# A change to a kernel

A Trainium2 kernel in raw Bass. Each change is traced through the code before it is run; then its result is given, and at the end why.

## The inputs

From the reference program:

~~~python
D_MODEL = 1024
BATCH = 1
SEQ = 512
DEPTH = 2
DEC_BATCH = 1
DEC_SEQ = 256
PAST_LEN = 128
RMS_EPS = 1e-6
HEAD_DIM = 64
NEG_INF = -1e30
A_PATTERNS = ((128, 1), (512, 4), (2048, 16))
A_GROUPS = 3
A_HEADS_PER_GROUP = 4
A_HEADS = A_GROUPS * A_HEADS_PER_GROUP
A_BLOCK = 64
A_IN = 3 * A_HEADS * HEAD_DIM
A_OUT = A_HEADS_PER_GROUP * HEAD_DIM
T5_BUCKETS = 32
T5_MAX_DISTANCE = 1024
B_HEADS = 12
B_Q_RANK = 384
B_KV_RANK = 256
B_NOPE = 64
B_ROPE = 32
B_V = 64
B_IN = B_Q_RANK + B_KV_RANK + B_ROPE
B_OUT = B_HEADS * B_V
B_QBLOCK = 128
ROPE_THETA = 10000.0
EVEN_IN = A_IN + B_IN
EVEN_OUT = A_OUT + B_OUT
GRID_W = 64
C_HEADS = 16
C_WIN_ROWS = 8
C_WIN_COLS = 16
C_COL_BLOCK = 16
C_KEY_COLS = C_COL_BLOCK + C_WIN_COLS
C_IN = 3 * C_HEADS * HEAD_DIM
C_OUT = C_HEADS * HEAD_DIM
N_EXPERTS = 16
EXPERT_FF = 1024
CAPACITY_FACTOR = 2
N_EVEN = (DEPTH + 1) // 2
N_ODD = DEPTH // 2
kernel_name = "hybrid_dilated_mla_natten_ec_moe_encoder"
_drawn_inputs = setup_inputs
def setup_inputs(seed: int = 0) -> dict:
    key = jax.random.key(seed)
    ks = jax.random.split(key, 24)
    def nrm(k, shape, scale):
        return jax.random.normal(k, shape, jnp.float32) * scale
    def gain(k, shape):
        return 1.0 + 0.02 * jax.random.normal(k, shape, jnp.float32)
    return {
        "x_prompt": jax.random.normal(ks[0], (BATCH, SEQ, D_MODEL), jnp.float32),
        "x_sample": jax.random.normal(ks[1], (DEC_BATCH, DEC_SEQ, D_MODEL), jnp.float32),
        "ln_mix_g": gain(ks[2], (DEPTH, D_MODEL)),
        "w_in_even": nrm(ks[3], (N_EVEN, D_MODEL, EVEN_IN), D_MODEL ** -0.5),
        "g_qa": gain(ks[4], (N_EVEN, B_Q_RANK)),
        "w_qb": nrm(ks[5], (N_EVEN, B_Q_RANK, B_HEADS * (B_NOPE + B_ROPE)), B_Q_RANK ** -0.5),
        "g_kva": gain(ks[6], (N_EVEN, B_KV_RANK)),
        "w_kvb": nrm(ks[7], (N_EVEN, B_KV_RANK, B_HEADS * (B_NOPE + B_V)), B_KV_RANK ** -0.5),
        "t5_table": nrm(ks[8], (T5_BUCKETS, A_HEADS), 0.2),
        "w_out_even": nrm(ks[9], (N_EVEN, EVEN_OUT, D_MODEL), EVEN_OUT ** -0.5),
        "w_in_odd": nrm(ks[10], (N_ODD, D_MODEL, C_IN), D_MODEL ** -0.5),
        "rpb": nrm(ks[11], (N_ODD, C_HEADS, 2 * C_WIN_ROWS - 1, 2 * C_WIN_COLS - 1), 0.2),
        "w_out_odd": nrm(ks[12], (N_ODD, C_OUT, D_MODEL), C_OUT ** -0.5),
        "ln_ffn_g": gain(ks[13], (DEPTH, D_MODEL)),
        "router": nrm(ks[14], (DEPTH, D_MODEL, N_EXPERTS), D_MODEL ** -0.5),
        "w_gate": nrm(ks[15], (DEPTH, N_EXPERTS, D_MODEL, EXPERT_FF), D_MODEL ** -0.5),
        "w_up": nrm(ks[16], (DEPTH, N_EXPERTS, D_MODEL, EXPERT_FF), D_MODEL ** -0.5),
        "w_down": nrm(ks[17], (DEPTH, N_EXPERTS, EXPERT_FF, D_MODEL), EXPERT_FF ** -0.5),
        "final_g": gain(ks[18], (D_MODEL,)),
    }
def setup_inputs(seed=0):
    import zlib
    import numpy as np
    out = dict(_drawn_inputs(seed))
    spreads = {}
    factors = {'ln_mix_g': 3.587,
     'g_qa': 7.273,
     'g_kva': 5.216,
     't5_table': 2.775,
     'final_g': 8.403,
     'ln_ffn_g': 5.22}
    for name, (base, spread) in spreads.items():
        noise = np.random.default_rng([zlib.crc32(name.encode()), seed]).standard_normal(out[name].shape)
        drawn = base * np.exp(spread * noise) if base else spread * noise
        out[name] = __import__('jax').numpy.asarray(drawn.astype(out[name].dtype))
    for name, factor in factors.items():
        out[name] = (out[name] * factor).astype(out[name].dtype)
    return out
~~~

## The kernel

This version passes the check below. Parts that the changes do not touch are left out, as marked.

~~~python
from contextlib import ExitStack
import concourse.bass as bass
from concourse import mybir
F32 = mybir.dt.float32
F32R = mybir.dt.float32r
U32 = mybir.dt.uint32
ALU = mybir.AluOpType
ACT = mybir.ActivationFunctionType
AX = mybir.AxisListType
P = 128
D = 1024
DC = D // P
PROMPT, SAMPLE = 512, 256
TOK = PROMPT + SAMPLE
NT = TOK // P
HALF = TOK // 2
HD = 64
EPS = 1e-6
# ... lines 19 to 22 left out
QR, KVR, ROPE = 384, 256, 32
# ... lines 24 to 26 left out
GRID = 64
CB = 16
NB = GRID // CB
C_ROWS, S_ROWS = PROMPT // GRID, SAMPLE // GRID
WIN = 3 * CB
DROWS = 15
NE = 16
FF = 1024
CAP_P, CAP_S = 2 * PROMPT // NE, 2 * SAMPLE // NE
CAP = CAP_P + CAP_S
OROW = AH * (HD + 2)
SLAB = 256
SLOTS = 3
A_BLOCKS = 16
S_AT, S_END = 32, 32 + NE
HIGH = 3.0e38
ARENA = 33920
# ... lines 44 to 47 left out
PARTS = 6
def after(n):
    return n + 3
class Unit:
    def __init__(self, nq, heads, kt, tiles, first_key, tile, last):
        self.nq, self.heads, self.kt, self.tiles = nq, heads, kt, tiles
        self.nk = kt * len(tiles)
        self.first_key = first_key
        self.tile = tile
        self.last = last
# ... lines 58 to 84 left out
    part = ap[:, 0:PROMPT] if t < 4 else ap[:, PROMPT:TOK]
# ... lines 86 to 92 left out
    part = ap[:, 0:PROMPT] if t < NB else ap[:, PROMPT:TOK]
# ... lines 94 to 100 left out
def program(nc, x_in, gains, w_a, w_qb, w_kvb, w_out, w_c, t5, onehot, rpb, router, w_gate, w_up, w_down,
            final_g, ident_in, col_mask, q_table, rope_in, y_out):
    es = ExitStack()
    with es:
        def sb(name, shape, dt=F32):
            return es.enter_context(nc.sbuf_tensor(name, shape, dt))
        def ps(name, shape):
            return es.enter_context(nc.psum_tensor(name, shape, F32))
        def sem(name):
            return es.enter_context(nc.semaphore(name))
# ... lines 111 to 116 left out
        xn_dram = [dram(f"normed_rows{l}", (TOK, D)) for l in range(2)]
        acc_dram = [dram(f"residual_rows{l}", (TOK, D)) for l in range(2)]
        with ExitStack() as shared:
            def part(name, *shape):
# ... lines 121 to 127 left out
        with ExitStack() as shared:
            shared.enter_context(nc.sbuf_tensor("below_hT", [P, NT * D], F32))
            n_hi = part("n_hi", DC, TOK)
            shared.enter_context(nc.sbuf_tensor("below_n_lo", [P, DC * TOK + C_PARTS_AT], F32))
            n_lo = part("n_lo", DC, TOK)
            qk_hi, qk_lo, v_hi, v_lo = (part(f"c_{k}", DC, 2 * P) for k in ("qk_hi", "qk_lo", "v_hi", "v_lo"))
            assert C_PARTS_AT + DC * TOK + 4 * DC * 2 * P <= ARENA - DC * D
        with ExitStack() as shared:
            shared.enter_context(nc.sbuf_tensor("below_arena", [P, NT * D + 2 * DC * TOK], F32))
            wo_hi = part("wo_hi", DC, D)
            shared.enter_context(nc.sbuf_tensor("below_wo_lo", [P, C_PARTS_AT + DC * TOK - DC * D], F32))
            wo_lo = part("wo_lo", DC, D)
            assert C_PARTS_AT + DC * TOK + DC * D <= ARENA - DC * D
        with ExitStack() as shared:
# ... lines 142 to 144 left out
            a_hi = part("a_hi", SLOTS, DC, SLAB)
            assert SLOTS * SLAB == TOK
        x = sb("x", [P, NT, D])
        hT = sb("hT", [P, DC, TOK])
# ... lines 149 to 157 stand in the diff
        rden = sb("rden", [P, 16, AH])
        stat = sb("stat", [P, 5, NT])
        rstd = sb("rstd", [P, 5, NT])
        bstat = sb("bstat", [P, 2, NT])
        brstd = sb("brstd", [P, 2, NT])
        class Carve:
            def __init__(self, at=0):
                self.at = at
# ... lines 166 to 176 left out
        proj_ps = ps("proj_ps", [P, 2, 512])
        score_ps = ps("score_ps", [P, 2, 512])
        pT_ps = ps("pT_ps", [P, 2, 512])
        o_ps = ps("o_ps", [P, 2, 512])
        seeded = []
        def slots(name):
# ... lines 183 to 189 stand in the diff
            eng.wait_ge(ended, 5 * (phases.index(name) + 1))
        settled = sem("settled")
        def settle(eng):
            eng.sem_inc(settled, 1)
        consts_in = sem("consts_in")
        class Norm:
            def __init__(self, name, k):
# ... lines 197 to 221 stand in the diff
                for t in range(NT):
                    act.activation(self.xn[:, t], x[:, t], ACT.Copy, scale=rstd[:, self.k, t:t + 1]).then_inc(norm_scaled, 1)
            def dve_stats(self, dve):
                dve.wait_ge(norm_squares, self.t0 + NT)
# ... lines 226 to 232 stand in the diff
                    for half in range(2):
                        n = self.n0 + 2 * t + half
                        pe.wait_ge(norm_evac, after(n - 2))
                        for c in range(4):
# ... lines 237 to 248 stand in the diff
                dve.wait_ge(consts_in, CONSTS)
                for n in range(2 * NT):
                    t, half = n // 2, n % 2
# ... lines 252 to 266 stand in the diff
                base, rows, row0 = (0, C_ROWS, 2 * t) if t < 4 else (PROMPT, S_ROWS, 2 * (t - 4))
                return [[a[:, 4 * half:4 * half + 4, base:base + NB * rows * CB].rearrange("p k (b r c) -> p k b r c", b=NB, r=rows)[:, :, :, row0 + r]
                         for a in (n_hi, n_lo)] for r in range(P // GRID)]
            def rows(self, n):
                if self.name == "mix0":
                    return [self.scaled_rows[:, n % 2].rearrange("p (c t) -> p c t", c=4)]
                slot = self.scaled_rows[:, n % 2].rearrange("p (c r b w) -> p c r b w", c=4, r=P // GRID, b=NB)
                return [slot[:, :, r] for r in range(P // GRID)]
            def act_hi(self, act, beside):
                for n in range(2 * NT):
                    if n in beside:
                        beside[n](act)
                    act.wait_ge(norm_evac, after(self.n0 + n))
                    for (hi, lo), rows in zip(self.places(n // 2, n % 2), self.rows(n)):
                        last = act.activation(hi, rows, ACT.Copy)
                    last.then_inc(self.hi_made, 1)
# ... lines 283 to 287 left out
        norm_scaled = sem("norm_scaled")
        norm_turned = slots("norm_turned")
        norm_evac = slots("norm_evac")
        rows_stored = sem("rows_stored")
        class Attention:
            def __init__(self, name, carve, bias):
# ... lines 294 to 306 left out
            def pe(self, pe, units, u0, t0, q, k, v, o_sb, beside=None):
                n, tile = len(units), 0
                for j in range(n + 4):
                    if j < n:
                        u = units[j]
                        pe.wait_ge(self.negated if self.bias else self.exped, after(u0 + j - 2))
# ... lines 313 to 422 left out
            def __init__(self, name):
                self.ready = slots(f"{name}_ready")
                self.act_out = slots(f"{name}_act_out")
                self.dve_out = slots(f"{name}_dve_out")
# ... lines 427 to 429 left out
            def pe(self, pe, blocks, h0, first=0):
                for n in range(first, len(blocks)):
                    self.pe_one(pe, blocks, h0, n)
# ... lines 433 to 465 left out
        def copy_to(dst, src, scale=None):
# ... lines 467 to 480 left out
        def cols(a, b, rows=P):
# ... lines 482 to 548 left out
            def split_lo(self, dve, s):
                dve.wait_ge(self.slab_hi, after(s))
                dve.tensor_tensor(a_lo[:, s % SLOTS], self.raw(s), a_hi[:, s % SLOTS].bitcast(F32), ALU.subtract).then_inc(self.slab_lo, 1)
# ... lines 552 to 735 left out
                def step(ins):
                    steps[0] += 1
                    ins.then_inc(self.chain, 1)
                    dve.wait_ge(self.chain, steps[0])
# ... lines 740 to 751 left out
                def step(ins):
                    steps[0] += 1
                    ins.then_inc(self.chain, 1)
                    dve.wait_ge(self.chain, steps[0])
# ... lines 756 to 767 left out
                def step(ins):
                    steps[0] += 1
                    ins.then_inc(self.joining, 1)
                    pool.wait_ge(self.joining, steps[0])
# ... lines 772 to 864 left out
            def sp(self, sp):
                with sp.Fori(1, B_PAIRS) as i:
                    sp.wait_ge(self.proj.ready, after(8 * i - 1))
                    sp.dma_start(self.wq, w_qb[i]).then_inc(self.pair_in, 16)
                    sp.dma_start(self.wkv, w_kvb[i]).then_inc(self.pair_in, 16)
# ... lines 870 to 949 left out
                def beside(d):
                    if d == 0:
                        pe.wait_ge(self.pair_in, 32 * i + 64)
                    self.proj.pe_one(pe, self.blocks(), 4 * i + 4, d)
# ... lines 954 to 995 left out
        class MixerC:
# ... lines 997 to 1055 left out
            def sp_first(self, sp):
                sp.dma_start(self.w, w_c[0]).then_inc(self.w_in, 16)
                sp.dma_start(self.w1, w_c[1]).then_inc(self.w1_in, 16)
# ... lines 1059 to 1071 left out
            def sp(self, sp):
                with sp.Fori(0, C_PAIRS // 2 - 1) as c:
                    self.sp_couple(sp, c)
                self.sp_couple(sp, C_PAIRS // 2 - 1, last=True)
# ... lines 1076 to 1078 left out
            def split_lo(self, pool, n, hi, dst, src=None):
                pool.wait_ge(self.w_hi, after(n))
                pool.tensor_tensor(dst[:], self.w if src is None else src, hi[:].bitcast(F32), ALU.subtract).then_inc(self.w_lo, 1)
# ... lines 1082 to 1107 left out
            def pool(self, pool):
                pool.wait_ge(self.mask_in, 16)
                with pool.Fori(0, C_PAIRS // 2 - 1) as c:
                    self.pool_couple(pool, c)
                self.pool_couple(pool, C_PAIRS // 2 - 1, last=True)
# ... lines 1113 to 1117 left out
            def pe_pair(self, pe, c, par, last=False):
# ... lines 1119 to 1121 left out
                def beside(d):
                    if d == 0:
                        pe.wait_ge(self.w_lo, after(3 * c + 2 + 2 * par))
                    self.proj.pe_one(pe, blocks, h0, d)
# ... lines 1126 to 1160 left out
            def dve_early(self, dve):
                dve.memset(self.q, 0.0).then_inc(self.zeroed, 1)
            def dve(self, dve):
# ... lines 1164 to 1171 left out
                with dve.Fori(0, C_PAIRS // 2 - 1) as c:
                    attend(c, 0, self.proj.dve_beside(dve, copies, 6 * c + 4))
                    attend(c, 1, self.proj.dve_beside(dve, copies, 6 * c + 6))
                    self.proj.out(dve, 1, copies, 6 * c + 6, first=4)
# ... lines 1176 to 1229 stand in the diff
                self.work = c(PROMPT)
# ... lines 1231 to 1293 stand in the diff
        gateT = sb("gateT", [P, 2 * NE])
        class Experts:
            def __init__(self):
                n = "moe"
# ... lines 1298 to 1330 left out
            def hi(self, run, i):
                half, slot = divmod(self.part_slot(run, i), PARTS // 2)
                return w_hi[half][:, slot]
            def lo(self, run, i):
                return w_lo[self.raw_slot(run, i)][:]
            def load(self, sp, run, e, i, first=False):
                m, s = i // NS, i % NS
                src = (w_gate, w_up, w_down)[m].rearrange("l e k n -> (l e) k n")[e - (m == 2)]
                if not first:
                    sp.wait_ge(self.used, after(self.number(run, e, i) - RAW))
                slot = self.raw_slot(run, i)
                sp.dma_start(self.raw[:, slot], src[s * SL * P:(s + 1) * SL * P, :].rearrange("(c p) n -> p c n", p=P)
                             ).then_inc(self.w_in[slot], 16)
            def sp_first(self, l):
                def f(sp):
                    for i in range(2 * NS):
                        self.load(sp, "first", NE * l, i, first=(l == 0))
                    for i in range(NS):
                        self.load(sp, "step", NE * l + 1, i, first=(l == 0))
                return f
            def sp(self, l):
                def f(sp):
# ... lines 1353 to 1358 left out
                    for s in range(NS):
                        slot = self.raw_slot("step", s)
                        sp.wait_ge(self.used, after(self.number("step", e1, s) - RAW))
# ... lines 1362 to 1364 left out
            def act_split_early(self, l):
                def f(act):
                    act.wait_ge(rows_stored, 16 * 2 * NT * (l + 1))
                    for i in range(PARTS):
                        self.split_hi(act, "first", NE * l, i)
                return f
            def pool_split_early(self, l):
                return lambda pool: [self.split_lo(pool, "first", NE * l, i) for i in range(PARTS)]
# ... lines 1373 to 1379 left out
            def split_lo(self, dve, run, e, i):
                dve.wait_ge(self.w_hi, after(self.number(run, e, i)))
                dve.tensor_tensor(self.lo(run, i), self.raw[:, self.raw_slot(run, i)], self.hi(run, i).bitcast(F32),
                                  ALU.subtract).then_inc(self.w_lo, 1)
# ... lines 1384 to 1491 left out
            def dve_x_lo(self, dve, e):
                dve.wait_ge(self.x_hi, after(e))
                dve.tensor_tensor(x_lo[:], self.xeT, x_hi[:].bitcast(F32), ALU.subtract).then_inc(self.x_lo, 1)
            def dve_h_lo(self, dve, e):
                dve.wait_ge(self.h_hi, after(e))
                dve.tensor_tensor(h_lo[:].rearrange("p (b c) t -> p b (c t)", b=2), o_ps[:, :, 0:4 * CAP],
                                  h_hi[:].bitcast(F32).rearrange("p (b c) t -> p b (c t)", b=2), ALU.subtract).then_inc(self.h_lo, 1)
            def dve_hid(self, dve, run, e):
                dve.wait_ge(self.silued, after(e))
                dve.wait_ge(self.used, after(self.number(run, e, 2 * NS - 1)))
                dve.wait_ge(self.h_turned, after(e - 1))
                dve.tensor_tensor(self.hid[:CAP, :], self.silu[:CAP, :], score_ps[:CAP].rearrange("p b n -> p (b n)"),
                                  ALU.mult).then_inc(self.hidden, 1)
# ... lines 1505 to 1542 left out
            def scatter(self, pool, l, e):
# ... lines 1544 to 1547 left out
                pool.indirect_dma_start(acc_dram[l], bass.IndirectOffsetOnAxis(self.scatter_idx[:CAP, :], 0),
                                        self.y[:CAP, :], None, compute_op=ALU.add).then_inc(self.scattered, 16)
            def pool(self, l):
                def f(pool):
# ... lines 1552 to 1555 left out
                        self.gather(pool, l, e + 1)
                        self.scatter(pool, l, e - 1)
                    self.scatter(pool, l, e1 - 2)
                    self.scatter(pool, l, e1 - 1)
# ... lines 1560 to 1569 stand in the diff
        final_gain = fc(D)
        y_sb = fc(NT, D)
        final_in, final_y, final_stored = sem("final_gain_in"), sem("final_y"), sem("final_stored")
        def run(eng, steps):
            for n in phases:
                for f in steps.get(n, ()):
                    f(eng)
                if n != "final":
                    end_phase(eng, n)
        block = es.enter_context(nc.Block())
        @block.sync
        def _(sp):
# ... lines 1582 to 1587 left out
            def load_x(sp):
                load_tiles(sp, x_in)
                sp.dma_start(ident[:], ident_in).then_inc(consts_in, 16)
                sp.dma_start(gcol[:], gains).then_inc(consts_in, 16)
                sp.dma_start(router_sb[:], router).then_inc(consts_in, 16)
                mix_a.sp_early(sp)
                mix_c.windows(sp)
            def reload_x(l, name):
# ... lines 1596 to 1616 stand in the diff
                for t in range(NT):
# ... lines 1618 to 1642 stand in the diff
            def final_dve(dve):
                final.dve_stats(dve)
                dve.wait_ge(final_in, 16)
# ... lines 1646 to 1659 stand in the diff
        n = np.abs(rel)
        large = 8 + (np.log(np.maximum(n, 1) / 8) / np.log(1024 / 8) * 8).astype(np.int32)
        return np.where(rel > 0, 16, 0) + np.where(n < 8, n, np.minimum(large, 15))
    onehot = np.zeros((33, 1024), np.float32)
    for at, n, zero, kind in ((0, 512, 255, 0), (512, 256, 127, 1), (768, 256, 127, 2)):
# ... lines 1665 to 1676 left out
    for first, j, deltas in ((0, 0, (0, 1)), (2, 1, (-1, 0, 1)), (5, 3, (-1, 0))):
# ... lines 1678 to 1687 left out
    scale = np.float32(96 ** -0.5)
# ... lines 1689 to 1691 left out
def kernel(x_prompt, x_sample, ln_mix_g, w_in_even, g_qa, w_qb, g_kva, w_kvb, t5_table, w_out_even,
# ... lines 1693 to 1697 left out
    def rows(w):
        return a(w).reshape(-1, P, w.shape[-1]).transpose(1, 0, 2)
    def column(g):
        return a(g).reshape(-1, P).T
# ... lines 1702 to 1712 left out
    wc = np.concatenate([wc_v, wc_qk], axis=1).reshape(3 * C_PAIRS // 2, P, DC, 2 * P)
    rpb_wide = np.zeros((2 * C_PAIRS, DROWS, 64), a(rpb).dtype)
    rpb_wide[:, :, 16:47] = a(rpb)[0]
# ... lines 1716 to 1722 stand in the diff
        "w_out": np.stack([rows(a(w_out_even)[0]), rows(a(w_out_odd)[0])]),
        "w_c": wc,
        "t5": a(t5_table),
# ... lines 1726 to 1740 left out
~~~

## The check

Each version is built for the chip and then run in the instruction-level simulator with its race detector on. The run must end, and the outputs must be finite and agree with the reference within bounds. A version can fail by a data race, a semaphore race, a deadlock, NaN or inf, wrong values, a read of memory that it has not written, or a refusal by the build. The simulator fills memory that was never written with NaN and refuses most reads of bytes that still belong to an earlier tile.

## Change 1, to the kernel above

~~~diff
--- before.py
+++ after.py
@@ -149,9 +149,9 @@
         aT = sb("aT", [P, DC, TOK])
         arena = sb("arena", [P, ARENA])
         ident = sb("ident", [P, P])
-        gcol = sb("gcol", [P, 37])
+        gcol = sb("gcol", [P, 38])
         g_of = {"mix0": gcol[:, 0:8], "ffn0": gcol[:, 8:16], "mix1": gcol[:, 16:24], "ffn1": gcol[:, 24:32]}
-        gq, gkv = gcol[:, 32:35], gcol[:, 35:37]
+        gq, gkv, eps = gcol[:, 32:35], gcol[:, 35:37], gcol[:, 37:38]
         router_sb = sb("router_sb", [P, 2, DC, NE])
         nmax = sb("nmax", [P, 16, AH])
         den = sb("den", [P, 16, AH])
@@ -183,7 +183,7 @@
             s = sem(name)
             seeded.append(s)
             return s
-        phases = ["mix0", "a", "b", "out0", "ffn0", "route0", "moe0", "mix1", "c", "out1", "ffn1", "route1", "moe1", "final"]
+        phases = ["mix0", "a", "b", "mid0", "moe0", "mix1", "c", "mid1", "moe1", "final"]
         ended = sem("ended")
         def end_phase(eng, name):
             eng.drain().then_inc(ended, 1)
@@ -197,25 +197,22 @@
                 self.name, self.k = name, k
                 c = Carve(ARENA - 8 * D)
                 self.xn = c(NT, D)
-                self.junk = Carve(DC * D)(D) if name.startswith("ffn") else c(D)
+                self.junk = c(D)
                 self.split = name in ("mix0", "mix1")
                 if self.split:
                     self.scaled_rows = c(2, 512)
                     self.hi_made = sem(f"norm_hi_made_{name}")
-                self.reloads = ("mix0", "mix1", "final").index(name) + 1 if name in ("mix0", "mix1", "final") else 0
+                self.reloads = k + 1
                 self.t0, self.n0 = NT * k, 2 * NT * k
             def act_squares(self, act):
                 for t in range(NT):
-                    if self.reloads and t % 2 == 0:
+                    if t % 2 == 0:
                         act.wait_ge(x_loaded[t // 2], 16 * self.reloads)
-                    if not self.reloads:
-                        act.wait_ge(out_added, after(2 * NT * (self.k // 2) + NT + t))
                     if t:
                         act.wait_ge(norm_squares, self.t0 + t)
                     act.activation(self.junk, x[:, t], ACT.Square, accum_out=stat[:, self.k, t:t + 1]).then_inc(norm_squares, 1)
             def act(self, act):
-                if self.reloads:
-                    self.act_squares(act)
+                self.act_squares(act)
                 act.wait_ge(norm_mean, self.k + 1)
                 act.activation(rstd[:, self.k], rstd[:, self.k], ACT.Sqrt).then_inc(norm_root, 1)
                 act.wait_ge(norm_rstd, self.k + 1)
@@ -226,7 +223,7 @@
                 dve.tensor_scalar(rstd[:, self.k], stat[:, self.k], 1.0 / D, EPS, ALU.mult, ALU.add).then_inc(norm_mean, 1)
                 dve.wait_ge(norm_root, self.k + 1)
                 dve.reciprocal(rstd[:, self.k], rstd[:, self.k]).then_inc(norm_rstd, 1)
-            def pe(self, pe, beside=None):
+            def pe(self, pe):
                 pe.wait_ge(consts_in, CONSTS)
                 for t in range(NT):
                     pe.wait_ge(norm_scaled, self.t0 + t + 1)
@@ -237,12 +234,6 @@
                             k = 4 * half + c
                             last = pe.transpose(proj_ps[:, half, c * P:(c + 1) * P], self.xn[:, t, k * P:(k + 1) * P], ident[:])
                         last.then_inc(norm_turned, 1)
-                    if beside and t:
-                        pe.wait_ge(norm_evac, after(self.n0 + 2 * t - 1))
-                        beside(pe, t - 1)
-                if beside:
-                    pe.wait_ge(norm_evac, after(self.n0 + 2 * NT - 1))
-                    beside(pe, NT - 1)
             def dve(self, dve):
                 self.dve_stats(dve)
                 g = g_of[self.name]
@@ -252,15 +243,11 @@
                     dve.wait_ge(norm_turned, after(self.n0 + n))
                     gg = g[:, 4 * half:4 * half + 4]
                     src = proj_ps[:, half].rearrange("p (c t) -> p c t", c=4)
-                    if self.split:
-                        slot = self.scaled_rows[:, n % 2].rearrange("p (c t) -> p c t", c=4)
-                        dve.tensor_tensor(slot, src, gg.unsqueeze(2).to_broadcast([P, 4, P]), ALU.mult).then_inc(norm_evac, 1)
-                        dve.wait_ge(self.hi_made, n + 1)
-                        for (hi, lo), rows in zip(self.places(t, half), self.rows(n)):
-                            last = dve.tensor_tensor(lo, rows, hi.bitcast(F32), ALU.subtract)
-                        continue
-                    dve.tensor_tensor(hT[:, 4 * half:4 * half + 4, t * P:(t + 1) * P], src,
-                                      gg.unsqueeze(2).to_broadcast([P, 4, P]), ALU.mult).then_inc(norm_evac, 1)
+                    slot = self.scaled_rows[:, n % 2].rearrange("p (c t) -> p c t", c=4)
+                    dve.tensor_tensor(slot, src, gg.unsqueeze(2).to_broadcast([P, 4, P]), ALU.mult).then_inc(norm_evac, 1)
+                    dve.wait_ge(self.hi_made, n + 1)
+                    for (hi, lo), rows in zip(self.places(t, half), self.rows(n)):
+                        last = dve.tensor_tensor(lo, rows, hi.bitcast(F32), ALU.subtract)
             def places(self, t, half):
                 if self.name == "mix0":
                     return [[a[:, 4 * half:4 * half + 4, t * P:(t + 1) * P] for a in (n_hi, n_lo)]]
@@ -1176,54 +1163,16 @@
                 c = C_PAIRS // 2 - 1
                 attend(c, 0, self.proj.dve_beside(dve, copies, 6 * c + 4))
                 attend(c, 1)
-        class OutProject:
+        class Middle:
             def __init__(self, l):
                 self.l = l
                 self.w = Carve(ARENA - DC * D)(DC, D)
                 a = [(aT[:, :, t * P:(t + 1) * P], n_hi[:, :, t * P:(t + 1) * P], n_lo[:, :, t * P:(t + 1) * P]) for t in range(NT)]
                 w = lambda h, c: tuple(m[:, c:c + DC // 2, h * 512:(h + 1) * 512] for m in (self.w, wo_hi, wo_lo))
-                self.pieces = [a[0], w(0, 0), w(0, DC // 2), *a[1:], w(1, 0), w(1, DC // 2)]
-            def sp(self, sp):
-                sp.dma_start(self.w, w_out[self.l]).then_inc(out_w_in, 16)
-            def pe(self, pe):
-                for n in range(2 * NT):
-                    t, half = n % NT, n // NT
-                    pe.wait_ge(out_added, after(2 * NT * self.l + n - 2))
-                    for c in range(DC):
-                        if c % (DC // 2) == 0:
-                            first = c == 0 and t == 0
-                            done = (2 if first else 3 + t) if half == 0 else len(self.pieces) - first
-                            pe.wait_ge(out_lo, len(self.pieces) * self.l + done)
-                        for k, (a, w) in enumerate(((n_hi, wo_hi), (n_lo, wo_hi), (n_hi, wo_lo))):
-                            last = pe.matmul(proj_ps[:, n % 2], a[:, c, t * P:(t + 1) * P], w[:, c, half * 512:(half + 1) * 512],
-                                             start=(c == 0 and k == 0), stop=(c == DC - 1 and k == 2))
-                    last.then_inc(out_ready, 1)
-            def act(self, act):
-                act.wait_ge(out_w_in, 16 * (self.l + 1))
-                for raw, hi, _ in self.pieces:
-                    act.activation(hi, raw, ACT.Copy).then_inc(out_hi, 1)
-            def split_lo(self, dve, i):
-                raw, hi, lo = self.pieces[i]
-                dve.wait_ge(out_hi, len(self.pieces) * self.l + i + 1)
-                dve.tensor_tensor(lo, raw, hi.bitcast(F32), ALU.subtract).then_inc(out_lo, 1)
-            def dve(self, dve):
-                for i in (0, 1, 2):
-                    self.split_lo(dve, i)
-                for n in range(2 * NT):
-                    t, half = n % NT, n // NT
-                    for i in {0: (3, 4), 1: (5,), 2: (6,), 3: (7, 8), 4: (9,)}.get(n, ()):
-                        self.split_lo(dve, i)
-                    dve.wait_ge(out_ready, after(2 * NT * self.l + n))
-                    xs = x[:, t, half * 512:(half + 1) * 512]
-                    dve.tensor_tensor(xs, xs, proj_ps[:, n % 2], ALU.add).then_inc(out_added, 1)
-        out_hi, out_lo = sem("out_hi"), sem("out_lo")
-        out_w_in = sem("out_w_in")
-        out_ready = slots("out_ready")
-        out_added = slots("out_added")
-        class Route:
-            def __init__(self, l):
-                self.l = l
-                c = Carve(3 * DC * FF)
+                self.pieces = [a[0], w(0, 0), w(0, DC // 2), w(1, 0), w(1, DC // 2), *a[1:]]
+                self.xn = Carve(ARENA - 8 * D)(NT, D)
+                c = Carve(ARENA - 2 * D)
+                self.junk = c(D)
                 self.z = c(NT, NE)
                 self.z2 = c(NT, NE)
                 self.m = c(NT)
@@ -1231,63 +1180,197 @@
                 self.vals = c(CAP_P)
                 self.idx = c(CAP_P).bitcast(U32)
                 self.idx_f = c(CAP_P)
+                self.stat, self.rstd = stat[:, 3 + l], rstd[:, 3 + l]
                 self.idxT = idxT[:, NE * l:NE * l + NE]
                 self.gateT = gateT[:, NE * l:NE * l + NE]
+                self.parts = ((0, 4, 0, NE, CAP_P, PROMPT), (4, NT, S_AT, S_END, CAP_S, SAMPLE))
+            def sp_weights(self, sp):
+                sp.dma_start(self.w, w_out[self.l]).then_inc(out_w_in, 16)
+            def store_x(self, sp, t):
+                sp.wait_ge(out_added, after(2 * (NT * self.l + t) + 1))
+                sp.dma_start(acc_dram[self.l][t * P:(t + 1) * P], x[:, t]).then_inc(rows_stored, 16)
+            def store_normed(self, sp, t):
+                sp.wait_ge(mid_scaled, NT * self.l + t + 1)
+                sp.dma_start(xn_dram[self.l][t * P:(t + 1) * P], self.xn[:, t]).then_inc(rows_stored, 16)
+            def sp(self, sp):
+                for t in range(NT):
+                    self.store_x(sp, t)
+                    if t:
+                        self.store_normed(sp, t - 1)
+                sp.wait_ge(out_ready, after(2 * NT * self.l + 2 * NT - 1))
+                self.store_normed(sp, NT - 1)
+                experts.sp_first(self.l)(sp)
+                sp.wait_ge(rows_stored, 16 * 2 * NT * (self.l + 1))
+            def pe_out(self, pe, t, half):
+                n = 2 * t + half
+                pe.wait_ge(out_added, after(2 * NT * self.l + n - 2))
+                for c in range(DC):
+                    if c % (DC // 2) == 0 and (t == 0 or half == 0):
+                        done = 2 + 2 * half + c // (DC // 2) if t == 0 else 5 + t
+                        pe.wait_ge(out_lo, len(self.pieces) * self.l + done)
+                    for k, (a, w) in enumerate(((n_hi, wo_hi), (n_lo, wo_hi), (n_hi, wo_lo))):
+                        last = pe.matmul(proj_ps[:, half], a[:, c, t * P:(t + 1) * P], w[:, c, half * 512:(half + 1) * 512],
+                                         start=(c == 0 and k == 0), stop=(c == DC - 1 and k == 2))
+                last.then_inc(out_ready, 1)
+            def pe_turn(self, pe, t):
+                pe.wait_ge(mid_scaled, NT * self.l + t + 1)
+                for half in range(2):
+                    pe.wait_ge(mid_evac, after(2 * (NT * self.l + t) + half - 2))
+                    for c in range(4):
+                        k = 4 * half + c
+                        last = pe.transpose(score_ps[:, half, c * P:(c + 1) * P], self.xn[:, t, k * P:(k + 1) * P], ident[:])
+                    last.then_inc(mid_turned, 1)
             def pe_logits(self, pe, t):
+                pe.wait_ge(mid_evac, after(2 * (NT * self.l + t) + 1))
                 for c in range(DC):
-                    last = pe.matmul(pT_ps[:, 0, t * NE:(t + 1) * NE], hT[:, c, t * P:(t + 1) * P], router_sb[:, self.l, c],
+                    last = pe.matmul(pT_ps[:, t // 4, t * NE:(t + 1) * NE], hT[:, c, t * P:(t + 1) * P], router_sb[:, self.l, c],
                                      start=(c == 0), stop=(c == DC - 1))
                 last.then_inc(route_logits, 1)
-            def pe(self, pe):
-                pe.wait_ge(route_aff, self.l + 1)
-                for t in range(NT):
-                    last = pe.transpose(score_ps[:NE, t // 4, (t % 4) * P:(t % 4 + 1) * P], self.z[:, t], ident[:])
+            def pe_affinities(self, pe, part):
+                pe.wait_ge(route_aff, 2 * self.l + part + 1)
+                for t in range(*self.parts[part][0:2]):
+                    last = pe.transpose(o_ps[:NE, part, t % 4 * P:(t % 4 + 1) * P], self.z[:, t], ident[:])
                 last.then_inc(route_turned, 1)
+            def pe_lists(self, pe):
                 pe.wait_ge(route_chosen, self.l + 1)
                 pe.transpose(proj_ps[:CAP_P, 1, 0:S_END], self.idx_f[:S_END, :], ident[:S_END, :S_END])
                 pe.transpose(proj_ps[:CAP_P, 1, S_END:2 * S_END], self.vals[:S_END, :], ident[:S_END, :S_END]).then_inc(route_lists, 1)
+            def pe(self, pe):
+                for t in range(NT):
+                    self.pe_out(pe, t, 0)
+                    if t == 5:
+                        self.pe_turn(pe, 4)
+                        self.pe_affinities(pe, 0)
+                    elif t >= 2:
+                        self.pe_logits(pe, t - 2)
+                    if t == 4:
+                        self.pe_turn(pe, 3)
+                    self.pe_out(pe, t, 1)
+                    if 1 <= t <= 3:
+                        self.pe_turn(pe, t - 1)
+                    elif t >= 4:
+                        self.pe_logits(pe, t - 1)
+                self.pe_turn(pe, 5)
+                self.pe_logits(pe, 5)
+                self.pe_affinities(pe, 1)
+                self.pe_lists(pe)
+            def act_split_hi(self, act):
+                act.wait_ge(out_w_in, 16 * (self.l + 1))
+                for raw, hi, _ in self.pieces:
+                    act.activation(hi, raw, ACT.Copy).then_inc(out_hi, 1)
+            def act_root(self, act, t):
+                act.wait_ge(out_added, after(2 * (NT * self.l + t) + 1))
+                act.activation(self.junk, x[:, t], ACT.Square, accum_out=self.stat[:, t:t + 1]).then_inc(mid_squared, 1)
+                act.wait_ge(mid_squared, NT * self.l + t + 1)
+                act.activation(self.rstd[:, t:t + 1], self.stat[:, t:t + 1], ACT.Sqrt, scale=1.0 / D, bias=eps).then_inc(mid_root, 1)
+            def act_scale(self, act, t):
+                act.wait_ge(mid_rstd, NT * self.l + t + 1)
+                act.activation(self.xn[:, t], x[:, t], ACT.Copy, scale=self.rstd[:, t:t + 1]).then_inc(mid_scaled, 1)
+            def act_exp(self, act, part):
+                n = slice(*self.parts[part][0:2])
+                act.wait_ge(route_shifted, 2 * self.l + part + 1)
+                act.activation(self.z2[:, n], self.z2[:, n], ACT.Exp).then_inc(route_exped, 1)
             def act(self, act):
-                act.wait_ge(route_exped, 2 * self.l + 1)
-                act.activation(self.z2, self.z2, ACT.Exp).then_inc(route_exped, 1)
-            def dve(self, dve):
-                steps = [0]
-                def step(ins):
-                    steps[0] += 1
-                    ins.then_inc(route_chain, 1)
-                    dve.wait_ge(route_chain, steps[0] + STEPS * self.l)
-                dve.wait_ge(route_logits, NT * (self.l + 1))
-                z = pT_ps[:, 0, 0:NT * NE].rearrange("p (t e) -> p t e", e=NE)
-                wide_m = self.m.unsqueeze(2).to_broadcast([P, NT, NE])
-                dve.memset(self.work[:S_END, :], -2.0)
-                dve.memset(self.vals[:S_END, :], 0.0)
-                step(dve.memset(self.idx_f[:S_END, :], 0.0))
-                step(dve.tensor_reduce(self.m, z, AX.X, ALU.max))
-                dve.tensor_tensor(self.z2, z, wide_m, ALU.subtract).then_inc(route_exped, 1)
-                dve.wait_ge(route_exped, 2 * self.l + 2)
-                step(dve.tensor_reduce(self.m, self.z2, AX.X, ALU.add))
-                step(dve.reciprocal(self.m, self.m))
-                dve.tensor_tensor(self.z, self.z2, wide_m, ALU.mult).then_inc(route_aff, 1)
-                dve.wait_ge(route_turned, self.l + 1)
-                step(dve.tensor_copy(self.work[:NE, :], score_ps[:NE, 0]))
-                step(dve.tensor_copy(self.work[S_AT:S_END, 0:SAMPLE], score_ps[:NE, 1, 0:SAMPLE]))
-                for r in range(0, CAP_P, 8):
-                    rows = S_END if r < CAP_S else NE
-                    left = self.work[:rows, :]
-                    step(dve.max(self.vals[:rows, r:r + 8], left))
-                    step(dve.max_index(self.idx[:rows, r:r + 8], self.vals[:rows, r:r + 8], left))
-                    if r + 8 < CAP_P:
-                        step(dve.match_replace(left, self.vals[:rows, r:r + 8], left, -1.0))
-                dve.tensor_copy(self.idx_f[:S_AT, 0:CAP_S], self.idx[:S_AT, 0:CAP_S])
-                dve.tensor_copy(self.idx_f[:NE, CAP_S:CAP_P], self.idx[:NE, CAP_S:CAP_P])
+                self.act_split_hi(act)
+                for t in range(NT):
+                    self.act_root(act, t)
+                    self.act_scale(act, t)
+                    if t == 4:
+                        self.act_exp(act, 0)
+                self.act_exp(act, 1)
+            def dve_split_lo(self, dve, i):
+                raw, hi, lo = self.pieces[i]
+                dve.wait_ge(out_hi, len(self.pieces) * self.l + i + 1)
+                dve.tensor_tensor(lo, raw, hi.bitcast(F32), ALU.subtract).then_inc(out_lo, 1)
+            def dve_add(self, dve, t, half):
+                dve.wait_ge(out_ready, after(2 * (NT * self.l + t) + half))
+                xs = x[:, t, half * 512:(half + 1) * 512]
+                dve.tensor_tensor(xs, xs, proj_ps[:, half], ALU.add).then_inc(out_added, 1)
+            def dve_invert(self, dve, t):
+                dve.wait_ge(mid_root, NT * self.l + t + 1)
+                dve.reciprocal(self.rstd[:, t:t + 1], self.rstd[:, t:t + 1]).then_inc(mid_rstd, 1)
+            def dve_turned(self, dve, t):
+                g = g_of[f"ffn{self.l}"]
+                for half in range(2):
+                    dve.wait_ge(mid_turned, after(2 * (NT * self.l + t) + half))
+                    dve.tensor_tensor(hT[:, 4 * half:4 * half + 4, t * P:(t + 1) * P], score_ps[:, half].rearrange("p (c t) -> p c t", c=4),
+                                      g[:, 4 * half:4 * half + 4].unsqueeze(2).to_broadcast([P, 4, P]), ALU.mult).then_inc(mid_evac, 1)
+            def step(self, dve, ins):
+                self.steps += 1
+                ins.then_inc(route_chain, 1)
+                dve.wait_ge(route_chain, self.steps + STEPS * self.l)
+            def dve_affinities(self, dve, part):
+                t0, t1 = self.parts[part][0:2]
+                n = slice(t0, t1)
+                dve.wait_ge(route_logits, NT * self.l + t1)
+                z = pT_ps[:, part, t0 * NE:t1 * NE].rearrange("p (t e) -> p t e", e=NE)
+                wide_m = self.m[:, n].unsqueeze(2).to_broadcast([P, t1 - t0, NE])
+                self.step(dve, dve.tensor_reduce(self.m[:, n], z, AX.X, ALU.max))
+                dve.tensor_tensor(self.z2[:, n], z, wide_m, ALU.subtract).then_inc(route_shifted, 1)
+                dve.wait_ge(route_exped, 2 * self.l + part + 1)
+                self.step(dve, dve.tensor_reduce(self.m[:, n], self.z2[:, n], AX.X, ALU.add))
+                self.step(dve, dve.reciprocal(self.m[:, n], self.m[:, n]))
+                dve.tensor_tensor(self.z[:, n], self.z2[:, n], wide_m, ALU.mult).then_inc(route_aff, 1)
+            def dve_work(self, dve, part):
+                at, end, _, width = self.parts[part][2:]
+                dve.wait_ge(route_turned, 2 * self.l + part + 1)
+                self.step(dve, dve.tensor_copy(self.work[at:end, 0:width], o_ps[:NE, part, 0:width]))
+            def dve_top(self, dve, part, rounds):
+                at, end, cap, width = self.parts[part][2:]
+                left = self.work[at:end, 0:width]
+                for r in rounds:
+                    vals = self.vals[at:end, 8 * r:8 * r + 8]
+                    self.step(dve, dve.max(vals, left))
+                    self.step(dve, dve.max_index(self.idx[at:end, 8 * r:8 * r + 8], vals, left))
+                    if 8 * r + 8 < cap:
+                        self.step(dve, dve.match_replace(left, vals, left, -1.0))
+            def dve_lists(self, dve):
+                dve.tensor_copy(self.idx_f[:NE, :], self.idx[:NE, :])
                 dve.tensor_scalar(self.idx_f[S_AT:S_END, 0:CAP_S], self.idx[S_AT:S_END, 0:CAP_S], float(PROMPT), None,
                                   ALU.add).then_inc(route_chosen, 1)
                 dve.wait_ge(route_lists, self.l + 1)
                 for lists, at in ((self.idxT, 0), (self.gateT, S_END)):
                     dve.tensor_copy(lists[:CAP_P, :], proj_ps[:CAP_P, 1, at:at + NE])
                     dve.tensor_copy(lists[CAP_P:CAP, :], proj_ps[:CAP_S, 1, at + S_AT:at + S_END]).then_inc(route_lists_out, 1)
-                assert steps[0] == STEPS
-        STEPS = 5 + 3 * (CAP_P // 8)
-        route_logits, route_exped, route_aff = sem("route_logits"), sem("route_exped"), sem("route_aff")
+            def dve(self, dve):
+                self.steps = 0
+                for i in range(6):
+                    self.dve_split_lo(dve, i)
+                dve.wait_ge(out_lo, len(self.pieces) * self.l + 5)
+                self.step(dve, dve.memset(self.vals[:S_END, :], 0.0))
+                self.step(dve, dve.memset(self.idx_f[:S_END, :], 0.0))
+                for t in range(NT):
+                    self.dve_add(dve, t, 0)
+                    if t == 4:
+                        self.dve_turned(dve, 3)
+                    if t == 5:
+                        self.dve_turned(dve, 4)
+                        self.dve_work(dve, 0)
+                        self.dve_top(dve, 0, range(0, 2))
+                    self.dve_add(dve, t, 1)
+                    if t < 4:
+                        self.dve_split_lo(dve, 6 + t)
+                    self.dve_invert(dve, t)
+                    if 1 <= t <= 3:
+                        self.dve_turned(dve, t - 1)
+                    if t == 4:
+                        self.dve_affinities(dve, 0)
+                self.dve_turned(dve, 5)
+                self.dve_top(dve, 0, range(2, 4))
+                self.dve_affinities(dve, 1)
+                self.dve_work(dve, 1)
+                self.dve_top(dve, 1, range(CAP_S // 8))
+                self.dve_top(dve, 0, range(4, CAP_P // 8))
+                self.dve_lists(dve)
+                assert self.steps == STEPS
+        out_hi, out_lo = sem("out_hi"), sem("out_lo")
+        out_w_in = sem("out_w_in")
+        out_ready = slots("out_ready")
+        out_added = slots("out_added")
+        mid_squared, mid_root, mid_rstd, mid_scaled = sem("mid_squared"), sem("mid_root"), sem("mid_rstd"), sem("mid_scaled")
+        mid_turned, mid_evac = slots("mid_turned"), slots("mid_evac")
+        STEPS = 10 + 3 * (CAP_P // 8) - 1 + 3 * (CAP_S // 8) - 1
+        route_logits, route_shifted, route_exped, route_aff = sem("route_logits"), sem("route_shifted"), sem("route_exped"), sem("route_aff")
         route_turned, route_chosen, route_lists = sem("route_turned"), sem("route_chosen"), sem("route_lists")
         route_chain, route_lists_out = sem("route_chain"), sem("route_lists_out")
         idxT = sb("idxT", [P, 2 * NE], U32)
@@ -1560,10 +1643,9 @@
                     pool.wait_ge(self.scattered, 16 * e1)
                 return f
         CONSTS = 48
-        norms = {n: Norm(n, k) for k, n in enumerate(("mix0", "ffn0", "mix1", "ffn1", "final"))}
+        norms = {n: Norm(n, k) for k, n in enumerate(("mix0", "mix1", "final"))}
         mix_a, mix_b, mix_c = MixerA(), MixerB(), MixerC()
-        outs = [OutProject(l) for l in range(2)]
-        routes = [Route(l) for l in range(2)]
+        mids = [Middle(l) for l in range(2)]
         experts = Experts()
         final = norms["final"]
         fc = Carve(8 * D)
@@ -1596,21 +1678,6 @@
                 def f(sp):
                     load_tiles(sp, acc_dram[l])
                 return f
-            def store_rows(l):
-                def f(sp):
-                    nm = norms[f"ffn{l}"]
-                    for t in range(NT):
-                        sp.wait_ge(norm_scaled, nm.t0 + t + 1)
-                        sp.dma_start(xn_dram[l][t * P:(t + 1) * P], nm.xn[:, t]).then_inc(rows_stored, 16)
-                    experts.sp_first(l)(sp)
-                    sp.wait_ge(rows_stored, 16 * 2 * NT * (l + 1))
-                return f
-            def store_x(l):
-                def f(sp):
-                    for t in range(NT):
-                        sp.wait_ge(out_added, after(2 * NT * l + NT + t))
-                        sp.dma_start(acc_dram[l][t * P:(t + 1) * P], x[:, t]).then_inc(rows_stored, 16)
-                return f
             def a_stores_landed(sp):
                 mix_a.stored(sp, sum(mix_a.tiles(g) for g in range(GROUPS)))
             def store_y(sp):
@@ -1618,25 +1685,23 @@
                     sp.wait_ge(final_y, t + 1)
                     sp.dma_start(y_out[t * P:(t + 1) * P], y_sb[:, t]).then_inc(final_stored, 16)
                 sp.wait_ge(final_stored, 16 * NT)
-            run(sp, {"mix0": [load_x], "a": [mix_a.sp, a_stores_landed], "b": [mix_b.sp_early, mix_a.join_sp, outs[0].sp, mix_b.sp],
-                     "out0": [store_x(0)], "ffn0": [store_rows(0)], "moe0": [experts.sp(0)],
-                     "mix1": [reload_x(0, "mix1"), mix_c.sp_first, mix_c.sp_early], "c": [outs[1].sp, mix_c.sp],
-                     "out1": [store_x(1)], "ffn1": [store_rows(1)], "moe1": [experts.sp(1)],
+            run(sp, {"mix0": [load_x], "a": [mix_a.sp, a_stores_landed], "b": [mix_b.sp_early, mix_a.join_sp, mids[0].sp_weights, mix_b.sp],
+                     "mid0": [mids[0].sp], "moe0": [experts.sp(0)],
+                     "mix1": [reload_x(0, "mix1"), mix_c.sp_first, mix_c.sp_early], "c": [mids[1].sp_weights, mix_c.sp],
+                     "mid1": [mids[1].sp], "moe1": [experts.sp(1)],
                      "final": [reload_x(1, "final"),
                                lambda sp: sp.dma_start(final_gain, final_g.to_broadcast([P, D])).then_inc(final_in, 16),
                                store_y]})
         @block.tensor
         def _(pe):
-            run(pe, {"mix0": [norms["mix0"].pe], "a": [mix_a.pe], "b": [mix_b.pe], "out0": [outs[0].pe],
-                     "ffn0": [lambda pe: norms["ffn0"].pe(pe, routes[0].pe_logits)], "route0": [routes[0].pe], "moe0": [experts.pe(0)],
-                     "mix1": [norms["mix1"].pe], "c": [mix_c.pe], "out1": [outs[1].pe],
-                     "ffn1": [lambda pe: norms["ffn1"].pe(pe, routes[1].pe_logits)], "route1": [routes[1].pe], "moe1": [experts.pe(1)]})
+            run(pe, {"mix0": [norms["mix0"].pe], "a": [mix_a.pe], "b": [mix_b.pe], "mid0": [mids[0].pe], "moe0": [experts.pe(0)],
+                     "mix1": [norms["mix1"].pe], "c": [mix_c.pe], "mid1": [mids[1].pe], "moe1": [experts.pe(1)]})
         @block.scalar
         def _(act):
             run(act, {"mix0": [norms["mix0"].act, lambda act: norms["mix0"].act_hi(act, {})], "a": [mix_a.act], "b": [mix_b.act],
-                      "out0": [outs[0].act, norms["ffn0"].act_squares], "ffn0": [norms["ffn0"].act, experts.act_split_early(0)], "route0": [routes[0].act], "moe0": [experts.act(0)],
+                      "mid0": [mids[0].act, experts.act_split_early(0)], "moe0": [experts.act(0)],
                       "mix1": [norms["mix1"].act, lambda act: norms["mix1"].act_hi(act, {1: mix_c.act_early_v, 4: mix_c.act_early_qk})], "c": [mix_c.act],
-                      "out1": [outs[1].act, norms["ffn1"].act_squares], "ffn1": [norms["ffn1"].act, experts.act_split_early(1)], "route1": [routes[1].act], "moe1": [experts.act(1)],
+                      "mid1": [mids[1].act, experts.act_split_early(1)], "moe1": [experts.act(1)],
                       "final": [final.act]})
         @block.vector
         def _(dve):
@@ -1646,14 +1711,12 @@
                 for t in range(NT):
                     dve.wait_ge(norm_scaled, final.t0 + t + 1)
                     dve.tensor_tensor(y_sb[:, t], final.xn[:, t], final_gain, ALU.mult).then_inc(final_y, 1)
-            run(dve, {"mix0": [mix_a.dve_early, norms["mix0"].dve], "a": [mix_a.dve], "b": [mix_b.dve], "out0": [outs[0].dve],
-                      "ffn0": [norms["ffn0"].dve], "route0": [routes[0].dve], "moe0": [experts.dve(0)],
-                      "mix1": [mix_c.dve_early, norms["mix1"].dve], "c": [mix_c.dve], "out1": [outs[1].dve],
-                      "ffn1": [norms["ffn1"].dve], "route1": [routes[1].dve], "moe1": [experts.dve(1)],
+            run(dve, {"mix0": [mix_a.dve_early, norms["mix0"].dve], "a": [mix_a.dve], "b": [mix_b.dve], "mid0": [mids[0].dve], "moe0": [experts.dve(0)],
+                      "mix1": [mix_c.dve_early, norms["mix1"].dve], "c": [mix_c.dve], "mid1": [mids[1].dve], "moe1": [experts.dve(1)],
                       "final": [final_dve]})
         @block.gpsimd
         def _(pool):
-            run(pool, {"mix0": [mix_a.pool_first], "a": [mix_a.pool_zero, mix_b.latent_pool], "b": [mix_a.merge_pool], "ffn0": [experts.pool_split_early(0)], "ffn1": [experts.pool_split_early(1)], "moe0": [experts.pool(0)], "mix1": [mix_c.pool_early], "c": [mix_c.pool], "moe1": [experts.pool(1)]})
+            run(pool, {"mix0": [mix_a.pool_first], "a": [mix_a.pool_zero, mix_b.latent_pool], "b": [mix_a.merge_pool], "mid0": [experts.pool_split_early(0)], "mid1": [experts.pool_split_early(1)], "moe0": [experts.pool(0)], "mix1": [mix_c.pool_early], "c": [mix_c.pool], "moe1": [experts.pool(1)]})
 def shape_constants():
     import numpy as np
     def bucket(rel):
@@ -1716,7 +1779,7 @@
     arrays = {
         "x_in": np.concatenate([a(x_prompt).reshape(-1, D), a(x_sample).reshape(-1, D)]),
         "gains": np.concatenate([column(ln_mix_g[0]), column(ln_ffn_g[0]), column(ln_mix_g[1]), column(ln_ffn_g[1]),
-                                 column(g_qa[0]), column(g_kva[0])], axis=1),
+                                 column(g_qa[0]), column(g_kva[0]), np.full((P, 1), EPS, np.float32)], axis=1),
         "w_a": np.stack([rows(w) for w in slabs]),
         "w_qb_pairs": qb.transpose(2, 1, 0, 3),
         "w_kvb_pairs": kvb,
~~~

### Trace

1. Hunks in order.
 - `gcol` grows from 37 to 38 columns; `eps` is column 37.
 - `phases` merges out, ffn and route into `mid0` and `mid1`.
 - `Norm` keeps three instances, with `reloads = k + 1` and `junk = c(D)`; `pe` loses `beside`; `dve` keeps only the split path.
 - `Middle` replaces `OutProject` and `Route`. It uses banks of proj, score, pT and o_ps, scratch at ARENA-8D and ARENA-2D, and the new `mid_*` and `route_shifted` semaphores.
 - The norm and mid lists, the step tables and the `gains` array follow.

2. Norm numbering. k is 0, 1, 2 for mix0, mix1, final, so `t0` = 0, 6, 12 and `reloads` = 1, 2, 3, the same reload counts as before. `stat` has five rows: norms use 0 to 2 and `stat[:, 3 + l]` uses 3 and 4. No row is shared. `final` never calls `dve`, so the lost unsplit branch has no caller.

3. eps. `"gains"` gains `np.full((P, 1), EPS)` as its last column, so 8·4+3+2+1 = 38. The operand is an SBUF `[P, 1]` pointer bias on ScalarE, which the Trainium skill allows. The load completes under `consts_in`, awaited in mix0, before the `ended` barrier. The growth is 4 bytes per partition; left-out allocations prevent a full space total.

4. Pieces. `[a[0], w(0,0), w(0,4), w(1,0), w(1,4), a[1..5]]` gives 10. For t=0, `done = 2 + 2 * half + c // 4` gives 2, 3, 4, 5, covering exactly the weights read. For t≥1, half 0 waits for 5+t: t=1 needs piece 5 (sixth), t=5 needs piece 9 (tenth). The Vector queue splits 0..5 first, then 6+t at t=0..3, so piece 9 is made at t=3. Each count is met in time, and half 1 reuses the same tile.

5. Overlaid bytes, first `self.w` at ARENA-8D, 8D long. `xn` covers its first 6D; junk and route scratch cover its last 2D. Could scratch be written while raw weights are still read? `act_root(0)` waits for `out_added` of (0,1), an increment that follows splits 0..5 on the Vector engine, which themselves waited for `out_hi`. `act_scale` waits for `mid_rstd`, later still. The early memsets of `vals` and `idx_f` are guarded by `dve.wait_ge(out_lo, ... + 5)`, so pieces 1 to 4 are finished. Scratch after junk is 96+96+6+512+64+64+64 = 902 floats, within D.

6. `n_hi` follows a filler of NT·D and so appears to share bytes with `hT`. Does `dve_turned(t)` destroy `n_hi` tile t too early? It waits for `mid_turned`, raised by `pe_turn(t)`, which comes after `pe_out(t, 1)` on the PE: turn(0) after out(1,1), turn(3) after out(4,0), turn(4) after out(5,0), turn(5) after out(5,1). The skill page on PSUM states that matmuls complete in program order. Only the tile's own columns are written, so later tiles survive.

7. PE and Vector schedules against deadlock.
 - t=0: PE out(0,0), out(0,1); Vector adds both, splits piece 6, inverts 0. ACT reaches root(0) after its ten splits, which need no Vector work.
 - t=2: PE logits(0) needs `mid_evac` of tile 0, made by Vector at the end of t=1 after PE turn(0). Met.
 - t=4: PE out(4,0), logits(2), turn(3), out(4,1), logits(3); Vector add, turned(3), add, invert(4), affinities(0). Affinities wait for four logits; ACT's exp follows scale(4), and invert(4) precedes affinities. No cycle.
 - t=5: PE out(5,0) needs add(4,0); turn(4) needs scale(4); affinities(0) needs `route_aff` 1, already raised. Vector add(5,0), turned(4), work(0), two top rounds, add(5,1). PE goes on to out(5,1) needing only add(4,1).
 - Tail: invert(5), scale(5), turn(5), turned(5), logits(5), affinities(1), exp, transpose, work(1), lists. Every link is produced before it is awaited.

8. PSUM. proj bank `half` is rewritten only after `out_added` of n-2. score bank `half` waits for `mid_evac` two back. Logits of t=0..3 lie in pT bank 0 and t=4,5 in bank 1; affinities(0) reads bank 0 after logits(3) while PE next writes bank 1 for logits(4). o_ps banks are split by part. Each logits group starts and ends before the next, so `first_mm` clearing bits in the bank cannot break an open group. `pe_lists` uses proj bank 1 after `route_chosen`, past add(5,1).

9. Semaphore counts in the route. `route_exped` is now raised only by ACT and reaches 2l+part+1, matching its wait; `route_shifted`, `route_aff` and `route_turned` count alike. Steps: 2 memsets, 6 in affinities, 2 in work, 8·3-1 = 23 and 4·3-1 = 11, total 44; STEPS = 10+23+11 = 44. Layer 1 offsets by 44.

10. Unwritten rows. The old `work` memset to -2 is gone; do rows 16..31 now get read? `dve_top` takes `work[at:end, 0:width]`, 0:16 by 512 or 32:48 by 256, each fully written by `dve_work`. Transposed `idx_f` and `vals` rows 16..31, and columns past CAP_S of rows 32..47, hold memset zeros. `idx[:NE, :]` is fully written by eight rounds. Both SBUF inputs of a call are sliced from the same `at`, 0 or 32, so they share a quadrant.

11. Chained Vector operations: each max, max_index and match_replace goes through `step`, which waits for its own completion. `m` is rewritten after `route_exped`, past the subtract.

12. Stores and expert loads. Six `store_x` and six `store_normed` make 12·16, the total of the waits. `sp_first` follows `out_ready` of n=11 and `mid_scaled` 6, so output matmuls have finished with `wo_hi`, `wo_lo` and `n_lo` before raw weights arrive. `act_split_early` follows `rows_stored` and ACT's last exp. The raw carve is left out; the former scratch start at `3 * DC * FF` = 24576 is consistent with it ending below, whereas live scratch now begins at 31872. Most former waits removed with the phases are replaced by counts per tile, per piece or per part above.

13. Weighing. No fault follows from the printed lines. The riskiest access is `dve_turned` writing `hT` over `n_hi`, closed by `dve.wait_ge(mid_turned, ...)`. What remains open are the left-out placements of the expert buffers and the space total. The forecast is that the version passes.

Verdict before the run: it passes the check (chance of passing: 83 in 100).

### Result

The version passed the check.

## Why change 1 passed

A near version failed with a data race:

~~~text
RaceCondition: Single-core race (core 0)
WRITE(arena) without proper synchronization with prior op READ(arena) which is DVE instruction #637, but this WRITE is only synchronized with DVE instructions through #632.
Prior Instruction I-9631 : DVE TensorTensor wait:S[out_hi]>=5 out=[dt.float32r@wo_lo_set+4608:[[8192, 128], [1024, 4], [1, 512]]] in=[dt.float32@arena_set+30336:[[33920, 128], [1024, 4], [1, 512]], dt.float32@wo_hi_set+4608:[[8192, 128], [1024, 4], [1, 512]]] op=AluOpType.subtract  update:S[out_lo]++1
Current Instruction I-9634 : DVE Memset out=[dt.float32@arena_set+33606:[[33920, 48], [1, 64]]] mode=Const constant=0  update:S[route_chain]++1
~~~

From that version to this one:

~~~diff
--- before.py
+++ after.py
@@ -1337,4 +1337,5 @@
                 for i in range(6):
                     self.dve_split_lo(dve, i)
+                dve.wait_ge(out_lo, len(self.pieces) * self.l + 5)
                 self.step(dve, dve.memset(self.vals[:S_END, :], 0.0))
                 self.step(dve, dve.memset(self.idx_f[:S_END, :], 0.0))
~~~

The place that the near version broke is the scratch laid over the raw output weights. `self.w` starts at ARENA-8D = 25728. `c = Carve(ARENA - 2 * D)` puts `vals` at 31872+1024+96+96+6+512 = 33606, which is the memset address in the message. Piece 4, `w(1, DC // 2)`, reads the arena from 30336 in four rows of 512, and its last row covers 33408 to 33919, so it contains `vals`.

The near version ran `self.dve_split_lo(dve, i)` for six pieces and then the memset of `vals`. The message names that pair: the subtract with `wait:S[out_hi]>=5` (DVE #637) reads the arena, and the memset was synchronized only through #632. Both are on the Vector engine, and by the message queue order alone was not enough.

The one added line, `dve.wait_ge(out_lo, len(self.pieces) * self.l + 5)`, makes pieces 0 to 4 complete first. Piece 5 is `a[1]` and reads `aT`, so five is enough. The same wait covers `idx_f` at 33734, and it stands before every `out_added`, so ACT's writes to `junk` and `xn` also come after the raw reads.

The rule comes from the message. The Trainium skill warns about same-engine read-after-write; for this write after a read it does not say. The near version's effect on a chip: not run.

The trace in hindsight. The forecast was right. 

Step 5 decided it: it quoted the `out_lo` wait and concluded that "pieces 1 to 4 are finished", which is the order the near version lacked. Its scratch sum of 902 recounts, as does step 9's 10+23+11 = 44. Step 13 ranked `dve_turned` over `n_hi` as the riskiest access; the near version's message shows the `vals` memset was a closer edge.

Steps 3 and 12 rested partly on left-out lines, the space total and the expert raw carve. The pass settles in the simulator that the build had room and that no race was found there.

To carry over. When scratch is carved over a buffer that the same Vector queue has just read, compute the overlapping addresses and look for a semaphore wait on those reads' completion before the first write, counting which pieces the wait covers.
